# A change to a kernel

A Trainium2 kernel in Tile. Each change is traced through the code before it is run; then its result is given, and at the end why.

## The inputs

From the reference program:

~~~python
D_MODEL = 1024
BATCH = 1
SEQ = 128
DEPTH = 2
DEC_BATCH = 1
DEC_SEQ = 1024
PAST_LEN = 256
GRID_W = 64
N_MIXERS = 2
N_GLA_LAYERS = (DEPTH + N_MIXERS - 1) // N_MIXERS
N_FNET_LAYERS = DEPTH // N_MIXERS
GLA_HEADS = 4
GLA_QK = D_MODEL // 2
GLA_V = D_MODEL
GLA_DK = GLA_QK // GLA_HEADS
GLA_DV = GLA_V // GLA_HEADS
GATE_RANK = 16
GATE_TAU = 16.0
CHUNK = 64
GLA_IN = 2 * GLA_QK + 2 * GLA_V + 2 * GATE_RANK
FNET_GROUPS = 4
FNET_GW = D_MODEL // FNET_GROUPS
FFN_DIM = 2816
CONV_W = 3
EPS = 1e-6
kernel_name = "hybrid_gla_fnet_diffusion_step"
_drawn_inputs = setup_inputs
def setup_inputs(seed: int = 0) -> dict:
    key = jax.random.key(seed)
    ks = jax.random.split(key, 24)
    f32 = jnp.float32
    nrm = lambda k, shape, s: jax.random.normal(k, shape, f32) * s
    D = D_MODEL
    return {
        'x_prompt': nrm(ks[0], (BATCH, SEQ, D), 1.0),
        'x_sample': nrm(ks[1], (DEC_BATCH, DEC_SEQ, D), 1.0),
        'state_gla': nrm(ks[2], (DEC_BATCH, N_GLA_LAYERS, 2, GLA_HEADS, GLA_DK, GLA_DV), 0.5),
        'c': nrm(ks[3], (DEC_BATCH, D), 1.0),
        'c_ctx': nrm(ks[4], (D,), 1.0),
        'norm_mix_g': 1.0 + nrm(ks[5], (DEPTH, D), 0.02),
        'norm_ffn_g': 1.0 + nrm(ks[6], (DEPTH, D), 0.02),
        'w_mod': nrm(ks[7], (DEPTH, D, 6 * D), 0.5 * D ** -0.5),
        'b_mod': nrm(ks[8], (DEPTH, 6 * D), 0.02),
        'gla_w_in': nrm(ks[9], (N_GLA_LAYERS, D, GLA_IN), D ** -0.5),
        'gla_w_g2': nrm(ks[10], (N_GLA_LAYERS, 2, GATE_RANK, GLA_QK), GATE_RANK ** -0.5),
        'gla_b_g': nrm(ks[11], (N_GLA_LAYERS, 2, GLA_QK), 0.1),
        'gla_norm_g': 1.0 + nrm(ks[12], (N_GLA_LAYERS, GLA_DV), 0.02),
        'gla_w_o': nrm(ks[13], (N_GLA_LAYERS, GLA_V, D), GLA_V ** -0.5),
        'fnet_w_in': nrm(ks[14], (N_FNET_LAYERS, D, D), D ** -0.5),
        'fnet_w_o': nrm(ks[15], (N_FNET_LAYERS, D, D), D ** -0.5),
        'ffn_w_up': nrm(ks[16], (DEPTH, D, 2 * FFN_DIM), D ** -0.5),
        'ffn_conv_w': nrm(ks[17], (DEPTH, CONV_W, FFN_DIM), CONV_W ** -0.5),
        'ffn_conv_b': nrm(ks[18], (DEPTH, FFN_DIM), 0.02),
        'ffn_w_down': nrm(ks[19], (DEPTH, FFN_DIM, D), FFN_DIM ** -0.5),
        'final_norm_g': 1.0 + nrm(ks[20], (D,), 0.02),
    }
def setup_inputs(seed=0):
    import zlib
    import numpy as np
    out = dict(_drawn_inputs(seed))
    spreads = {}
    factors = {'state_gla': 8.0,
     'norm_ffn_g': 7.225,
     'gla_norm_g': 8.0,
     'ffn_conv_b': 8.0,
     'final_norm_g': 2.946}
    for name, (base, spread) in spreads.items():
        noise = np.random.default_rng([zlib.crc32(name.encode()), seed]).standard_normal(out[name].shape)
        drawn = base * np.exp(spread * noise) if base else spread * noise
        out[name] = __import__('jax').numpy.asarray(drawn.astype(out[name].dtype))
    for name, factor in factors.items():
        out[name] = (out[name] * factor).astype(out[name].dtype)
    return out
~~~

## The kernel

This version passes the check below. Parts that the changes do not touch are left out, as marked.

~~~python
import numpy as np
import concourse.bass as bass
import concourse.tile as tile
from concourse import mybir
F32 = mybir.dt.float32
F32R = mybir.dt.float32r
I32 = mybir.dt.int32
U8 = mybir.dt.uint8
AF = mybir.ActivationFunctionType
ALU = mybir.AluOpType
PSUM = bass.MemoryType.PSUM
DRAM = bass.MemoryType.DRAM
P = 128
D = 1024
KT = D // P
LAT = 1024
CTX = 128
T = LAT + CTX
CH = 384
NCH = 3
FFN = 2816
NF = FFN // P
H = 4
EPS = 1e-6
TAU = 16.0
LEVELS = (64, 32, 16, 8, 4, 2, 1)
NP2 = 258 + 256
EXP_SET = "natural_log_exp_and_others"
DBG = None
def trunk(tc, a, o):
    nc = tc.nc
    V, S, G, PE = nc.vector, nc.scalar, nc.gpsimd, nc.tensor
    from contextlib import ExitStack
    ctx = ExitStack()
    con = ctx.enter_context(tc.tile_pool(name="con", bufs=1))
    sb = ctx.enter_context(tc.tile_pool(name="sb", bufs=1))
    pp = ctx.enter_context(tc.tile_pool(name="pp", bufs=1, space=PSUM))
    dr = ctx.enter_context(tc.tile_pool(name="dr", bufs=1, space=DRAM))
    def page(name, dt=F32):
        return sb.tile([P, 2 * T], dt, tag="u", bufs=14, name=name)
    def t15(name, dt=F32):
        return sb.tile([P, CH], dt, tag="t", bufs=5, name=name)
    def t30(name, dt=F32):
        return sb.tile([P, 2, CH], dt, tag="m3", bufs=5, name=name)
    def mm_ps(name):
        return pp.tile([P, 512], F32, tag="mm", bufs=4, name=name)
    def at_ps(name):
        return pp.tile([P, 512], F32, tag="at", bufs=4, name=name)
    def cols(ch):
        return slice(ch * CH, (ch + 1) * CH)
    def parts(ch):
        return [(slice(0, CH), 0)] if ch < 2 else [(slice(0, LAT - 2 * CH), 0), (slice(LAT - 2 * CH, CH), 1)]
    def raw_w(src, n, name):
        raw = sb.tile([P, 1032], F32, tag="wr", bufs=2, name=name)
        nc.sync.dma_start(raw[:, :n], src)
        return raw
    def split(raw, n, name):
        hi = sb.tile([P, 1032], F32R, tag="wh", bufs=6, name=name + "h")
        lo = sb.tile([P, 1032], F32R, tag="wh", bufs=6, name=name + "l")
        S.activation(hi[:, :n], raw[:, :n], AF.Copy)
        G.tensor_tensor(lo[:, :n], raw[:, :n], hi[:, :n].bitcast(F32), op=ALU.subtract)
        return hi, lo
    def weight(src, n, name):
        with tc.high_priority():
            return split(raw_w(src, n, name), n, name)
    def mm3(ps, whl, xhl, first, last):
        (wh, wl), (xh, xl) = whl, xhl
        PE.matmul(ps, lhsT=wh, rhs=xh, start=first, stop=False)
        PE.matmul(ps, lhsT=wh, rhs=xl, start=False, stop=False)
        PE.matmul(ps, lhsT=wl, rhs=xh, start=False, stop=last)
    def const(name, shape, dt=F32, src=None):
        t = con.tile(shape, dt, name=name)
        if src is not None:
            nc.sync.dma_start(t, src)
        return t
    cs = const("cs", [P, KT, 32], src=a["cc"])
    sel = const("sel", [P, 8], src=a["sel"])
# ... lines 78 to 80 left out
    ident = const("ident", [P, P], src=a["ident"])
    bmod = const("bmod", [P, 2, 6, 8], src=a["bmod"])
    gains = const("gains", [P, 5, KT], src=a["gains"])
    b_g = const("b_g", [P, 2, H], src=a["b_g"])
# ... lines 85 to 88 left out
    mraw = sb.tile([P, 1032], F32, tag="wr", bufs=2, name="mraw")
    nc.sync.dma_start(mraw[:, :len(LEVELS) * P], a["mask"])
    V.tensor_copy(mask.rearrange("p l i -> p (l i)"), mraw[:, :len(LEVELS) * P])
    nones = const("nones", [P, P])
# ... lines 93 to 95 left out
    mean = const("mean", [P, 2])
    V.memset(mean, 1.0 / D)
    epsc = const("epsc", [P, 1])
    V.memset(epsc, EPS)
    reset = const("reset", [P, CH])
    V.memset(reset, 1.0)
    V.memset(reset.rearrange("p (c i) -> p c i", i=P)[:, :, 0:1], 0.0)
    modT = const("modT", [P, 2, 6, 8, 2])
    scA = const("scA", [P, 4, 8, 2])
    def mod_pair(l, jp, get):
        ps = at_ps(f"mod{l}{jp}")
        for k in range(KT):
            w = get(k)
            for g in range(4):
                PE.matmul(ps[32 * g:32 * g + 32, :], lhsT=cs[:, k, :], rhs=w[g],
                          start=(k == 0), stop=(k == KT - 1), tile_position=(0, 32 * g))
        row = sb.tile([P, 2, CH], F32, tag="m3", bufs=5, name=f"mrow{l}{jp}")
        row = row.rearrange("p a b -> p (a b)")[:, :512]
        S.activation(row, ps, AF.Copy)
        pt = at_ps(f"modt{l}{jp}")
        for s4 in range(4):
            PE.matmul(pt[:, s4 * 8:s4 * 8 + 8], lhsT=row[:, s4 * P:(s4 + 1) * P], rhs=sel, start=True, stop=True)
        pv = pt[:, :32].rearrange("p (s g c) -> p g s c", s=4, g=4)
        for jj in range(2):
            j = 2 * jp + jj
            bv = bmod[:, l, j, :].rearrange("p (g s) -> p g s", g=2)[:, :, :, None].to_broadcast([P, 2, 4, 2])
            V.tensor_tensor(modT[:, l, j].rearrange("p (g s) c -> p g s c", g=2),
                            pv[:, 2 * jj:2 * jj + 2], bv, op=ALU.add)
    def mod_ring(l, jp):
        def get(k):
            ws = [raw_w(a["wmod"][l, 2 * jp + jj, k], 1024, f"wm{l}{jp}{k}{jj}") for jj in range(2)]
            return [ws[g // 2][:, (g % 2) * 512:(g % 2) * 512 + 512] for g in range(4)]
        mod_pair(l, jp, get)
    def scale_of(i, l, j):
        V.scalar_tensor_tensor(scA[:, i], modT[:, l, j], 1.0, gains[:, i, :, None].to_broadcast([P, 8, 2]),
                               op0=ALU.add, op1=ALU.mult)
        return lambda m, c: scA[:, i, m, c:c + 1]
    def vec(l, j):
        return lambda m, c: modT[:, l, j, m, c:c + 1]
    def rstd(X, ch):
        acc = t15(f"acc{ch}")
        for m in range(KT):
            if m == 0:
                S.activation(acc, X(m, ch), AF.Square)
            else:
                sq = t15(f"sq{ch}")
                S.activation(sq, X(m, ch), AF.Square)
                V.tensor_tensor(acc, acc, sq, op=ALU.add)
        ps = at_ps(f"var{ch}")
        for c in range(3):
            PE.matmul(ps[:, 2 * c:2 * c + 2], lhsT=acc[:, c * P:(c + 1) * P], rhs=mean, start=True, stop=True)
        v = sb.tile([P, 3, 4], F32, tag="nw", bufs=2, name=f"nw{ch}")
        half, y, w = (v[:, :, i] for i in range(3))
        V.tensor_scalar(w, ps[:, :6].rearrange("p (c two) -> p c two", two=2)[:, :, 0], EPS, None, op0=ALU.add)
        V.tensor_scalar(half, w, 0.5, None, op0=ALU.mult)
        V.tensor_scalar(y.bitcast(I32), w.bitcast(I32), 1, None, op0=ALU.logical_shift_right)
        V.tensor_scalar(y.bitcast(I32), y.bitcast(I32), -1, 0x5F3759DF, op0=ALU.mult, op1=ALU.add)
        for _ in range(3):
            V.tensor_tensor(w, y, y, op=ALU.mult)
# ... lines 155 to 162 left out
    def norm_split(X, ch, A, B, Hp):
        pr = rstd(X, ch)
        for m in range(KT):
            hi, lo = Hp[m][:, ch * CH:(ch + 1) * CH], Hp[m][:, T + ch * CH:T + (ch + 1) * CH]
            u = t15(f"u{ch}")
            for s, c in parts(ch):
                V.scalar_tensor_tensor(u[:, s], X(m, ch)[:, s], A(m, c), pr[:, s], op0=ALU.mult, op1=ALU.mult)
                S.activation(hi[:, s], u[:, s], AF.Identity, bias=B(m, c))
                V.scalar_tensor_tensor(lo[:, s], u[:, s], B(m, c), hi[:, s].bitcast(F32),
                                       op0=ALU.add, op1=ALU.subtract)
    def xpages(name):
        pages = [page(f"{name}{i}") for i in range(4)]
        def X(m, ch):
            return pages[m // 2][:, (m % 2) * T + ch * CH:(m % 2) * T + (ch + 1) * CH]
        def whole(m):
            return pages[m // 2][:, (m % 2) * T:(m % 2) * T + T]
        return pages, X, whole
    def load_x(pages, src):
        for i in range(4):
            nc.sync.dma_start(pages[i].rearrange("p (m t) -> p m t", m=2),
                              src[2 * i:2 * i + 2].rearrange("m p t -> p m t"))
    def hcol(Hp, k, ch):
        return Hp[k][:, ch * CH:(ch + 1) * CH], Hp[k][:, T + ch * CH:T + (ch + 1) * CH]
    xp, X, _ = xpages("x")
    load_x(xp, a["xT"])
    def get0(k):
        w = page(f"wm0_{k}")
        nc.sync.dma_start(w[:, :2048].rearrange("p (j n) -> p j n", j=2), a["wmod"][0, 0:2, k].rearrange("j p n -> p j n"))
        return [w[:, g * 512:(g + 1) * 512] for g in range(4)]
    mod_pair(0, 0, get0)
    Hp = [page(f"h{k}", F32R) for k in range(KT)]
    A, B = scale_of(0, 0, 1), vec(0, 0)
    for ch in range(NCH):
        norm_split(X, ch, A, B, Hp)
    W3 = sb.tile([P, 2, 512], F32R, tag="w4", bufs=1, name="W3")[:96]
    w3r = sb.tile([P, 1032], F32, tag="wr", bufs=2, name="w3r")
    nc.sync.dma_start(w3r[:96, :1024], a["wg2"])
    w3f = W3.rearrange("p z n -> p (z n)")
    S.activation(w3f, w3r[:96, :1024], AF.Copy)
    V.tensor_tensor(w3f[64:96], w3r[64:96, :1024], w3f[64:96].bitcast(F32), op=ALU.subtract)
    def proj(whl, evict, n=P, name="pj"):
        for ch in range(NCH):
            ps = mm_ps(f"{name}{ch}")
            for k in range(KT):
                mm3(ps[:n, :CH], [w[:, k * n:(k + 1) * n] for w in whl], hcol(Hp, k, ch), k == 0, k == KT - 1)
            evict(ch, ps)
    G3 = sb.tile([P, T], F32R, tag="g4", bufs=1, name="G3")[:96]
    def ev_glr(ch, ps):
        S.activation(G3[:, cols(ch)], ps[:96, :CH], AF.Copy)
        V.tensor_tensor(G3[32:64, cols(ch)], ps[32:64, :CH], G3[32:64, cols(ch)].bitcast(F32), op=ALU.subtract)
    proj(weight(a["wglr"], KT * 96, "wglr"), ev_glr, n=96, name="glr")
    ot_dram = [dr.tile([2, P, T], F32, name=f"ot{h}") for h in range(3)]
    FB = T
    def gla_qk(h):
        qk = page(f"qk{h}")
        proj(weight(a["wqkvr"][h, 1], 1024, f"wk{h}"),
             lambda ch, ps: V.tensor_copy(qk[:, cols(ch)], ps[:, :CH]), name="pk")
        proj(weight(a["wqkvr"][h, 0], 1024, f"wq{h}"),
             lambda ch, ps: S.activation(qk[:, T + ch * CH:T + (ch + 1) * CH], ps[:, :CH], AF.Copy,
                                         scale=float(P) ** -0.5), name="pq")
        return qk
    def gla_gates(h):
        bb = page(f"bb{h}")
        for ch in range(NCH):
            for z in range(2):
                ps = mm_ps(f"lg{z}")
                PE.matmul(ps[:, :CH], lhsT=W3[:, z, h * P:(h + 1) * P], rhs=G3[:, cols(ch)], start=True, stop=True)
                e, m = t15("ge"), t15("gm")
                bias = b_g[:, z, h:h + 1]
                S.activation(e, ps[:, :CH], AF.Abs, bias=bias)
                V.tensor_scalar(m, ps[:, :CH], bias, 0.0, op0=ALU.add, op1=ALU.min)
                S.activation(e, e, AF.Exp, scale=-1.0)
                S.activation(e, e, AF.Ln, bias=1.0)
                V.tensor_tensor(m, m, e, op=ALU.subtract)
                out = bb[:, z * FB + ch * CH:z * FB + (ch + 1) * CH]
                if z == 0:
                    V.tensor_tensor_scan(out, reset, m, 0.0, op0=ALU.mult, op1=ALU.add)
                else:
                    V.tensor_tensor_scan(out[:, ::-1], reset, m[:, ::-1], 0.0, op0=ALU.mult, op1=ALU.add)
        return bb
    def gla_v(h):
        v = page(f"v{h}")
        whl = [weight(a["wqkvr"][h, 2 + i], 1024, f"wv{h}{i}") for i in range(2)]
        for c in range(9):
            ps = mm_ps(f"pv{c}")
            for k in range(KT):
                wh, wl = (w[:, (k % 4) * 256:(k % 4) * 256 + 256] for w in whl[k // 4])
                xh, xl = Hp[k][:, c * P:(c + 1) * P], Hp[k][:, T + c * P:T + (c + 1) * P]
                mm3(ps[:, :256], (xh, xl), (wh, wl), k == 0, k == KT - 1)
            S.activation(v[:, c * 256:(c + 1) * 256], ps[:, :256], AF.Copy)
        return v
    def gla_r(h):
        r = page(f"r{h}")
        for i in range(2):
            proj(weight(a["wqkvr"][h, 4 + i], 1024, f"wr{h}{i}"),
                 lambda ch, ps: S.activation(r[:, i * T + ch * CH:i * T + (ch + 1) * CH], ps[:, :CH], AF.Copy),
                 name="pr")
        with tc.tile_critical():
            S.activation(r, r, AF.Silu)
            S.preload_act_table_set(EXP_SET)
        return r
    def view(t, off, *dims):
        return bass.AP(tensor=t.tensor, offset=t.offset + off, ap=[list(t.ap[0]), *[list(d) for d in dims]])
    def new_state(z, h, ps):
        st = sb.tile([P, 256], F32, tag="sb", bufs=5, name="ns")
        V.tensor_copy(st, ps[:, :256])
        nc.sync.dma_start(o["state"][z, h], st)
    def khat(qk, bb, z, cg):
        e = t15("ke")
        ref = view(bb, z * FB + cg * CH + (P - 1 if z == 0 else 0), [P, 3], [0, P])
        b = bb[:, z * FB + cg * CH:z * FB + (cg + 1) * CH]
        V.tensor_tensor(e.rearrange("p (c i) -> p c i", i=P), ref, b.rearrange("p (c i) -> p c i", i=P), op=ALU.subtract)
        S.activation(e, e, AF.Exp, scale=1.0 / TAU)
        G.tensor_tensor(e, e, qk[:, cols(cg)], op=ALU.mult)
        ps = at_ps("kt")
        for c in range(3):
            PE.transpose(ps[:, c * P:(c + 1) * P], e[:, c * P:(c + 1) * P], ident)
        kt = sb.tile([P, CH], F32, tag="kt", bufs=2, name="kt")
        S.activation(kt, ps[:, :CH], AF.Copy)
        return kt
    def kv(kt, v, c):
        ps = at_ps("kv")
        PE.matmul(ps[:, :256], lhsT=kt[:, (c % 3) * P:(c % 3 + 1) * P], rhs=v[:, c * 256:(c + 1) * 256],
                  start=True, stop=True)
        return ps
    def attention(h, qk, bb, v, r):
        dec = sb.tile([P, 2, 9], F32, tag="dec", bufs=2, name="dec")
        S.activation(dec, view(bb, P - 1, [FB - P + 1, 2], [P, 9]), AF.Exp, scale=1.0 / TAU)
        sf = page(f"sf{h}")
        nc.sync.dma_start(sf[:, :256], a["state"][0, h])
        for cg in range(3):
            kt = khat(qk, bb, 0, cg)
            for c in range(3 * cg, 3 * cg + 3):
                if c == 7:
                    continue
                ps = kv(kt, v, c)
                if c == 8:
                    new_state(0, h, ps)
                else:
                    V.scalar_tensor_tensor(sf[:, (c + 1) * 256:(c + 2) * 256], sf[:, c * 256:(c + 1) * 256],
                                           dec[:, 0, c:c + 1], ps[:, :256], op0=ALU.mult, op1=ALU.add)
        s_b = sb.tile([P, 256], F32, tag="sb", bufs=5, name="sb")
        nc.sync.dma_start(s_b, a["state"][1, h])
        sbs = {7: s_b}
        for cg in (2, 1, 0):
            kt = khat(qk, bb, 1, cg)
            for c in range(3 * cg + 2, 3 * cg - 1, -1):
                if c == 0:
                    continue
                ps = kv(kt, v, c)
                if c == 8:
                    new_state(1, h, ps)
                else:
                    s_n = sb.tile([P, 256], F32, tag="sb", bufs=5, name="sb")
                    V.scalar_tensor_tensor(s_n, sbs[c], dec[:, 1, c:c + 1], ps[:, :256], op0=ALU.mult, op1=ALU.add)
                    sbs[c - 1] = s_n
            att = t15("A")
            ps = at_ps("lv")
            for c in range(3):
                s = cg * CH + c * P
                PE.matmul(ps[:, c * P:(c + 1) * P], lhsT=qk[:, s:s + P], rhs=qk[:, T + s:T + s + P], start=True, stop=True)
            S.activation(att, ps[:, :CH], AF.Copy, scale=2.0)
            for li, s in enumerate(LEVELS):
                nb = CH // (2 * s)
                base = cg * CH
                e, kq = t30("le"), t30("lkq")
                ref = view(bb, base + s - 1, [2 * s, nb], [FB + 1, 2], [0, s])
                if s > 1:
                    V.tensor_tensor(view(e, 0, [2 * s, nb], [s, 2], [1, s]), ref,
                                    view(bb, base, [2 * s, nb], [FB + s, 2], [1, s]), op=ALU.subtract)
                V.tensor_tensor(view(e, CH + s, [2 * s, nb], [-s, 2], [1, s]),
                                view(bb, base + s, [2 * s, nb], [FB - s, 2], [1, s]), ref, op=ALU.subtract)
                if s > 1:
                    S.activation(e, e, AF.Exp, scale=1.0 / TAU)
                    V.tensor_tensor(kq, e, view(qk, base, [T, 2], [1, CH]), op=ALU.mult)
                    kk, kb = kq, 0
                else:
                    S.activation(e[:, 1], e[:, 1], AF.Exp, scale=1.0 / TAU)
                    V.tensor_tensor(kq[:, 1], e[:, 1], qk[:, T + base:T + base + CH], op=ALU.mult)
                    kk, kb = qk, base
                ps = at_ps("lv")
                for c in range(3):
                    PE.matmul(ps[:, c * P:(c + 1) * P], lhsT=view(kk, kb + c * P, [1, P]),
                              rhs=kq[:, 1, c * P:(c + 1) * P], start=True, stop=True)
                V.copy_predicated(att.rearrange("p (c i) -> p c i", i=P),
                                  mask[:, li, None, :].to_broadcast([P, 3, P]),
                                  ps[:, :CH].rearrange("p (c i) -> p c i", i=P))
            qb = t30("qb")
            S.activation(qb, view(bb, cg * CH, [FB, 2], [1, CH]), AF.Exp, scale=1.0 / TAU)
            V.tensor_tensor(qb, qb, view(qk, T + cg * CH, [0, 2], [1, CH]), op=ALU.mult)
            po = [at_ps(f"o{d}") for d in range(2)]
            for d in range(2):
                for c in range(3):
                    cc = 3 * cg + c
                    out = po[d][:, c * P:(c + 1) * P]
                    PE.matmul(out, lhsT=v[:, cc * 256 + d * P:cc * 256 + (d + 1) * P], rhs=att[:, c * P:(c + 1) * P],
                              start=True, stop=(cc == 8))
                    if cc < 8:
                        PE.matmul(out, lhsT=sf[:, cc * 256 + d * P:cc * 256 + (d + 1) * P],
                                  rhs=qb[:, 0, c * P:(c + 1) * P], start=False, stop=False)
                        PE.matmul(out, lhsT=sbs[cc][:, d * P:(d + 1) * P],
                                  rhs=qb[:, 1, c * P:(c + 1) * P], start=False, stop=True)
            sq0, sq1 = t15("os0"), t15("os1")
            S.activation(sq0, po[0][:, :CH], AF.Square)
            S.activation(sq1, po[1][:, :CH], AF.Square)
            V.tensor_tensor(sq0, sq0, sq1, op=ALU.add)
            ps = at_ps("ov")
            PE.matmul(ps[:, :CH], lhsT=o256, rhs=sq0, start=True, stop=True)
            S.activation(sq1, ps[:, :CH], AF.Ln, bias=epsc[:, 0:1])
# ... lines 372 to 384 left out
    def split_ot(h, d, cg, src):
        if (h, d) not in ots:
            ots[h, d] = page(f"ot{h}{d}", F32R)
        hi = ots[h, d][:, cols(cg)]
        lo = ots[h, d][:, T + cg * CH:T + (cg + 1) * CH]
        S.activation(hi, src, AF.Copy)
        V.tensor_tensor(lo, src, hi.bitcast(F32), op=ALU.subtract)
    def load_ot(h):
        for cg in range(3):
            raw = t30("otr")
            nc.sync.dma_start(raw, ot_dram[h][:, :, cols(cg)].rearrange("d p t -> p d t"))
            for d in range(2):
                split_ot(h, d, cg, raw[:, d])
    def w_out(hs, X):
        gate = vec(0, 2)
        for m2 in range(4):
            whl = weight(a["gwo"][hs[0] // 2, m2], 1024, f"wo{hs[0]}{m2}")
            for mi in range(2):
                m = 2 * m2 + mi
                for ch in range(NCH):
                    ps = mm_ps(f"wo{ch}")
                    for k in range(4):
                        q = mi * 512 + k * P
                        t = ots[hs[k // 2], k % 2]
                        mm3(ps[:, :CH], [w[:, q:q + P] for w in whl],
                            (t[:, cols(ch)], t[:, T + ch * CH:T + (ch + 1) * CH]), k == 0, k == 3)
                    for s, c in parts(ch):
                        x = X(m, ch)[:, s]
                        V.scalar_tensor_tensor(x, ps[:, s], gate(m, c), x, op0=ALU.mult, op1=ALU.add)
    qk, bb = gla_qk(0), gla_gates(0)
    v = gla_v(0)
    for h in range(H):
        r = gla_r(h)
        attention(h, qk, bb, v, r)
        if h == 0:
            mod_ring(0, 1)
            mod_ring(0, 2)
        if h < 3:
            qk, bb = gla_qk(h + 1), gla_gates(h + 1)
            v = gla_v(h + 1)
    xp, X, Xw = xpages("x1")
    load_x(xp, a["xT"])
    load_ot(0)
    load_ot(1)
    w_out((0, 1), X)
    load_ot(2)
    w_out((2, 3), X)
    if DBG:
        DBG("gla", tc, X)
    def ffn(l, X):
        Hp = [page(f"fh{l}{k}", F32R) for k in range(KT)]
        A, B = scale_of(2 * l + 1, l, 4), vec(l, 3)
        for ch in range(NCH):
            norm_split(X, ch, A, B, Hp)
        gate = vec(l, 5)
        for fb in range(0, NF, 2):
            hid, wds = [], []
            for f in (fb, fb + 1):
                hd = page(f"hid{l}{f % 2}", F32R)
                hid.append(hd)
                wa = weight(a["wup"][l, f, 0], 1024, f"wa{l}_{f}")
                wg = weight(a["wup"][l, f, 1], 1024, f"wg{l}_{f}")
                w0, w1, w2 = (convw[:, l, i, f:f + 1] for i in range(3))
                for ch in range(NCH):
                    pa, pg = mm_ps("pa"), mm_ps("pg")
                    for w, ps in ((wa, pa), (wg, pg)):
                        for k in range(KT):
                            mm3(ps[:, :CH], [x[:, k * P:(k + 1) * P] for x in w], hcol(Hp, k, ch), k == 0, k == KT - 1)
                    t = t15("cv")
                    S.activation(t, pa[:, :CH], AF.Identity, bias=convb[:, l, f:f + 1], scale=w1)
                    av = pa[:, :CH].rearrange("p (r i) -> p r i", i=64)
                    tv = t.rearrange("p (r i) -> p r i", i=64)
                    V.scalar_tensor_tensor(tv[:, :, 1:], av[:, :, :-1], w0, tv[:, :, 1:], op0=ALU.mult, op1=ALU.add)
                    V.scalar_tensor_tensor(tv[:, :, :-1], av[:, :, 1:], w2, tv[:, :, :-1], op0=ALU.mult, op1=ALU.add)
                    if ch == 2:
                        b = LAT - 2 * CH + 64
                        V.scalar_tensor_tensor(t[:, b:b + 1], pa[:, b - 1:b], w0, t[:, b:b + 1], op0=ALU.mult, op1=ALU.add)
                        V.scalar_tensor_tensor(t[:, b - 1:b], pa[:, b:b + 1], w2, t[:, b - 1:b], op0=ALU.mult, op1=ALU.add)
                    S.activation(t, t, AF.Silu)
                    V.tensor_tensor(t, t, pg[:, :CH], op=ALU.mult)
                    hi, lo = hd[:, cols(ch)], hd[:, T + ch * CH:T + (ch + 1) * CH]
                    S.activation(hi, t, AF.Copy)
                    V.tensor_tensor(lo, t, hi.bitcast(F32), op=ALU.subtract)
            wds = [weight(a["wdn"][l, f], 1024, f"wd{l}_{f}") for f in (fb, fb + 1)]
            for ch in range(NCH):
                for m in range(KT):
                    ps = at_ps("pd")
                    for i in range(2):
                        mm3(ps[:, :CH], [x[:, m * P:(m + 1) * P] for x in wds[i]],
                            (hid[i][:, cols(ch)], hid[i][:, T + ch * CH:T + (ch + 1) * CH]), i == 0, i == 1)
                    for s, c in parts(ch):
                        x = X(m, ch)[:, s]
                        V.scalar_tensor_tensor(x, ps[:, s], gate(m, c), x, op0=ALU.mult, op1=ALU.add)
    ffn(0, X)
    if DBG:
        DBG("ffn0", tc, X)
    wprime = [dr.tile([KT, P, NP2], F32, name=f"wp{i}") for i in range(2)]
    def fold_weights():
        csh, csl = None, None
        for g in range(4):
            if g % 2 == 0:
                raw = raw_w(a["dft_c"], 516, f"dc{g}")
                cl = sb.tile([P, 1032], F32R, tag="wh", bufs=6, name=f"dcs{g}")
                S.activation(cl[:, :516], raw[:, :516], AF.Copy)
                G.tensor_tensor(cl[:, 516:], raw[:, :516], cl[:, :516].bitcast(F32), op=ALU.subtract)
            ws = [split(raw_w(a["fwinT"][g, i], 1024, f"fw{g}{i}"), 1024, f"fw{g}{i}") for i in range(2)]
            for f in range(KT):
                ps = mm_ps(f"wp{f}")
                for i in range(2):
                    mm3(ps[:, :258], [w[:, f * P:(f + 1) * P] for w in ws[i]],
                        (cl[:, i * 258:(i + 1) * 258], cl[:, 516 + i * 258:516 + (i + 1) * 258]), i == 0, i == 1)
                t = t15(f"wpt{f}")
                V.tensor_copy(t[:, :258], ps[:, :258])
                gg = g % 2
                wp = wprime[g // 2][f]
                nc.sync.dma_start(wp[:, gg * P:(gg + 1) * P], t[:, 0:P])
                nc.sync.dma_start(wp[:, 256 + gg:257 + gg], t[:, P:P + 1])
                nc.sync.dma_start(wp[:, 258 + gg * P:258 + (gg + 1) * P], t[:, 130:258])
    mod_ring(1, 0)
    mod_ring(1, 1)
    mod_ring(1, 2)
    fold_weights()
    xs_dram = dr.tile([KT, P, T], F32, name="xs")
    A, B = scale_of(2, 1, 1), vec(1, 0)
    hp = [page(f"fn{i}") for i in range(4)]
    for ch in range(NCH):
        pr = rstd(X, ch)
        for m in range(KT):
            hv = hp[m // 2][:, (m % 2) * T + ch * CH:(m % 2) * T + (ch + 1) * CH]
            for s, c in parts(ch):
                V.scalar_tensor_tensor(hv[:, s], X(m, ch)[:, s], A(m, c), pr[:, s], op0=ALU.mult, op1=ALU.mult)
                S.activation(hv[:, s], hv[:, s], AF.Identity, bias=B(m, c))
    for i in range(4):
        nc.sync.dma_start(xs_dram[2 * i:2 * i + 2].rearrange("m p t -> p m t"), xp[i].rearrange("p (m t) -> p m t", m=2))
    fp = []
    for m in range(KT):
        u = hp[m // 2][:, (m % 2) * T:(m % 2) * T + T]
        f = page(f"fo{m}", F32R)
        d, s = t30("fd"), t30("fs")
        d, s = (x.rearrange("p a b -> p (a b)") for x in (d, s))
        V.tensor_tensor(d[:, :512], u[:, 0:512], u[:, 512:1024], op=ALU.subtract)
        G.tensor_tensor(s[:, :512], u[:, 0:512], u[:, 512:1024], op=ALU.add)
        w, w2 = t30("fw"), t30("fw2")
        w, w2 = (x.rearrange("p a b -> p (a b)") for x in (w, w2))
        V.tensor_copy(w[:, 0:1], d[:, 0:1])
# ... lines 530 to 534 left out
        G.tensor_copy(w[:, 640:768], u[:, LAT:T])
        V.tensor_tensor(w2[:, 0:255], d[:, 1:256], d[:, 257:512][:, ::-1], op=ALU.add)
        V.tensor_copy(w2[:, 255:256], d[:, 256:257])
        V.tensor_tensor(w2[:, 256:383], d[:, 513:640], d[:, 641:768][:, ::-1], op=ALU.add)
        V.tensor_copy(w2[:, 383:384], d[:, 640:641])
        for src, n, off in ((w, 768, 0), (w2, 384, 768)):
            S.activation(f[:, off:off + n], src[:, :n], AF.Copy)
            V.tensor_tensor(f[:, T + off:T + off + n], src[:, :n], f[:, off:off + n].bitcast(F32), op=ALU.subtract)
        fp.append(f)
    cos_rows = [0, 128, 256, 384, 512, 640]
    sin_rows = [768, 896, 1024, 384, 512, 640]
    nyq = sb.tile([P, T], F32R, tag="g4", bufs=1, name="nyq")
    V.memset(nyq.bitcast(F32), 0.0)
    nyq = nyq.rearrange("p (i j r) -> p i j r", i=6, j=2)
    pqs = []
    for pr_ in range(2):
        dat = [page(f"dat{i}", F32R) for i in range(3)]
        def dv(tt, typ, lohi, g):
            off = (tt % 2) * 1024 + typ * 512 + lohi * 256 + g * P
            return dat[tt // 2][:, off:off + P]
        for typ in range(2):
            rows = (cos_rows, sin_rows)[typ]
            n = (258, 256)[typ]
            pss = [(mm_ps if i < 4 else at_ps)(f"st{i}") for i in range(6)]
            for k2 in range(4):
                src = wprime[pr_][2 * k2:2 * k2 + 2, :, typ * 258:typ * 258 + n].rearrange("k p n -> p k n")
                with tc.high_priority():
                    raw = sb.tile([P, 1032], F32, tag="wr", bufs=2, name="wpr")
                    nc.sync.dma_start(raw[:, :2 * n].rearrange("p (k n) -> p k n", k=2), src)
                    whl = split(raw, 2 * n, "wp")
                for kk in range(2):
                    k = 2 * k2 + kk
                    for i in range(6):
                        mm3(pss[i][:, :n], (fp[k][:, rows[i]:rows[i] + P], fp[k][:, T + rows[i]:T + rows[i] + P]),
                            [w[:, kk * n:(kk + 1) * n] for w in whl], k == 0, k == KT - 1)
            for i in range(6):
                off = (i % 2) * 1024 + typ * 512
                hi, lo = dat[i // 2][:, off:off + 256], dat[i // 2][:, off + 256:off + 512]
                S.activation(hi, pss[i][:, :256], AF.Copy)
                V.tensor_tensor(lo, pss[i][:, :256], hi.bitcast(F32), op=ALU.subtract)
                if typ == 0:
                    src = pss[i][:, None, 256:258].to_broadcast([P, 3, 2])
                    nv = [nyq[:, i, j].rearrange("p (r c) -> p r c", r=3)[:, :, 2 * pr_:2 * pr_ + 2] for j in range(2)]
                    V.tensor_copy(nv[0], src)
                    V.tensor_tensor(nv[1], src, nv[0].bitcast(F32), op=ALU.subtract)
        pq = [page(f"pq{pr_}{i}", F32R) for i in range(3)]
        pqs.append(pq)
        def pqv(pq, g, typ, hl, half):
            i = (g * 2 + typ) * 4 + hl * 2 + half
            return pq[i // 6][:, (i % 6) * CH:(i % 6 + 1) * CH]
# ... lines 585 to 614 left out
    wny = sb.tile([P, D], F32R, tag="w4", bufs=1, name="wny")[:96]
    raw = sb.tile([P, 1032], F32, tag="wr", bufs=2, name="wnyr")
# ... lines 617 to 620 left out
    for m in range(KT):
        with tc.high_priority():
            raw = raw_w(a["fwo"][m], 1024, f"fo{m}")
            whl = [sb.tile([P, 1032], F32R, tag="wh", bufs=6, name=f"fw{i}") for i in range(2)]
# ... lines 625 to 635 left out
        for typ, ps in ((0, psA), (1, psB)):
# ... lines 637 to 667 left out
def _levels():
    i = np.arange(P)
    out = np.zeros((P, len(LEVELS), P), np.float32)
    for n, s in enumerate(LEVELS):
        b = i // (2 * s)
        h = (i // s) % 2
        out[:, n] = (b[:, None] == b[None]) & (h[:, None] != h[None])
    return out
def _dft():
# ... lines 677 to 681 left out
    dft_c = c.reshape(2, P, 258).transpose(1, 0, 2).reshape(P, 516)
    def cs(l, lp, L):
        ang = 2 * np.pi * ((l[:, None] * lp[None]) % L) / L
        return np.cos(ang), -np.sin(ang)
    def lay(x):
        return x.reshape(-1, P, x.shape[1]).transpose(1, 0, 2).reshape(P, -1)
# ... lines 688 to 709 left out
    sel = z((P, 8), np.float32)
# ... lines 711 to 725 left out
    def kmaj(x):
        return x.reshape(KT, P, -1).transpose(1, 0, 2).reshape(P, -1)
    tiles = z((H, 6, P, 1024), np.float32)
    for h in range(H):
        tiles[h, 0] = kmaj(w[:, h * P:(h + 1) * P])
        tiles[h, 1] = kmaj(w[:, 512 + h * P:512 + (h + 1) * P])
        v = kmaj(w[:, 1024 + h * 256:1024 + (h + 1) * 256])
        tiles[h, 2], tiles[h, 3] = v[:, :1024], v[:, 1024:]
# ... lines 734 to 759 left out
_OUTS = {"yT": (KT, P, T), "state": (2, H, P, 256)}
def build(arrays):
    import concourse.bacc as bacc
    nc = bacc.Bacc("TRN2", target_bir_lowering=False, num_devices=1)
    ins = {n: nc.dram_tensor(f"in_{n}", x.shape, mybir.dt.from_np(x.dtype), kind="ExternalInput").ap()
           for n, x in arrays.items()}
    outs = {n: nc.dram_tensor(f"out_{n}", s, F32, kind="ExternalOutput").ap() for n, s in _OUTS.items()}
    with tile.TileContext(nc) as tc:
        trunk(tc, ins, outs)
    return nc
def kernel(**inputs):
    from concourse.bass_utils import run_bass_kernel_spmd
    arrays = layouts(inputs)
    nc = build(arrays)
    r = run_bass_kernel_spmd(nc, [{f"in_{n}": x for n, x in arrays.items()}], core_ids=[0])
    y = r.results[0]["out_yT"].reshape(D, T).T
    st = r.results[0]["out_state"].reshape(1, 1, 2, H, P, 256)
    return (np.ascontiguousarray(y[LAT:]).reshape(1, CTX, D), np.ascontiguousarray(y[:LAT]).reshape(1, LAT, D), np.ascontiguousarray(st))
~~~

## The check

Each version is built for the chip and then run in the instruction-level simulator with its race detector on. The run must end, and the outputs must be finite and agree with the reference within bounds. A version can fail by a data race, a semaphore race, a deadlock, NaN or inf, wrong values, a read of memory that it has not written, or a refusal by the build. The simulator fills memory that was never written with NaN and refuses most reads of bytes that still belong to an earlier tile. Tile gives a tile its slot at its first write; tiles of one tag take their slots in the order in which the code first writes them, while other ready work may be reordered; a deadlock over slots is found when the kernel is built. The race detector takes semaphore waits and drains, with what follows from them, as order. Queue order serves between TensorE's matmuls and transposes, except in the row-tile case below; on another engine it does not order a compute instruction's write after an earlier compute instruction's read, whatever the distance. It also counts as data races, when nothing orders them, two engines on one PSUM bank and 32-partition quadrant, reads included; two matmuls from different row tiles of one tiling mode into one bank and quadrant; and two Pool instructions in which different Q7 cores both read or both write the same 16 partitions, the cores being counted from each operand's start partition. A wait on an engine's compute instruction covers its earlier compute instructions. Most reads of SBUF or PSUM bytes last written under another tensor's name are refused, padding included.

## Change 1, to the kernel above

~~~diff
--- before.py
+++ after.py
@@ -1,3 +1,4 @@
+from contextlib import ExitStack, contextmanager
 import numpy as np
 import concourse.bass as bass
 import concourse.tile as tile
@@ -30,7 +31,6 @@
 def trunk(tc, a, o):
     nc = tc.nc
     V, S, G, PE = nc.vector, nc.scalar, nc.gpsimd, nc.tensor
-    from contextlib import ExitStack
     ctx = ExitStack()
     con = ctx.enter_context(tc.tile_pool(name="con", bufs=1))
     sb = ctx.enter_context(tc.tile_pool(name="sb", bufs=1))
@@ -41,9 +41,9 @@
     def t15(name, dt=F32):
         return sb.tile([P, CH], dt, tag="t", bufs=5, name=name)
     def t30(name, dt=F32):
-        return sb.tile([P, 2, CH], dt, tag="m3", bufs=5, name=name)
+        return sb.tile([P, 2, CH], dt, tag="m3", bufs=4, name=name)
     def mm_ps(name):
-        return pp.tile([P, 512], F32, tag="mm", bufs=4, name=name)
+        return pp.tile([P, 512], F32, tag="mm", bufs=3, name=name)
     def at_ps(name):
         return pp.tile([P, 512], F32, tag="at", bufs=4, name=name)
     def cols(ch):
@@ -102,30 +102,45 @@
     V.memset(reset.rearrange("p (c i) -> p c i", i=P)[:, :, 0:1], 0.0)
     modT = const("modT", [P, 2, 6, 8, 2])
     scA = const("scA", [P, 4, 8, 2])
-    def mod_pair(l, jp, get):
-        ps = at_ps(f"mod{l}{jp}")
-        for k in range(KT):
-            w = get(k)
-            for g in range(4):
-                PE.matmul(ps[32 * g:32 * g + 32, :], lhsT=cs[:, k, :], rhs=w[g],
-                          start=(k == 0), stop=(k == KT - 1), tile_position=(0, 32 * g))
-        row = sb.tile([P, 2, CH], F32, tag="m3", bufs=5, name=f"mrow{l}{jp}")
-        row = row.rearrange("p a b -> p (a b)")[:, :512]
-        S.activation(row, ps, AF.Copy)
-        pt = at_ps(f"modt{l}{jp}")
-        for s4 in range(4):
-            PE.matmul(pt[:, s4 * 8:s4 * 8 + 8], lhsT=row[:, s4 * P:(s4 + 1) * P], rhs=sel, start=True, stop=True)
-        pv = pt[:, :32].rearrange("p (s g c) -> p g s c", s=4, g=4)
-        for jj in range(2):
-            j = 2 * jp + jj
-            bv = bmod[:, l, j, :].rearrange("p (g s) -> p g s", g=2)[:, :, :, None].to_broadcast([P, 2, 4, 2])
-            V.tensor_tensor(modT[:, l, j].rearrange("p (g s) c -> p g s c", g=2),
-                            pv[:, 2 * jj:2 * jj + 2], bv, op=ALU.add)
-    def mod_ring(l, jp):
-        def get(k):
-            ws = [raw_w(a["wmod"][l, 2 * jp + jj, k], 1024, f"wm{l}{jp}{k}{jj}") for jj in range(2)]
-            return [ws[g // 2][:, (g % 2) * 512:(g % 2) * 512 + 512] for g in range(4)]
-        mod_pair(l, jp, get)
+    def mod_steps(l, js, get):
+        for j in js:
+            ps = pp.tile([P, 256], F32, tag="md", bufs=1, name=f"mod{l}{j}")
+            for k in range(KT):
+                w = get(l, j, k)
+                for g in range(4):
+                    PE.matmul(ps[32 * g:32 * g + 32, :], lhsT=cs[:, k, :], rhs=w[:, g * 256:(g + 1) * 256],
+                              start=(k == 0), stop=(k == KT - 1), tile_position=(0, 32 * g))
+                yield
+            row = t15(f"mrow{l}{j}")
+            S.activation(row[:, :256], ps, AF.Copy)
+            pt = pp.tile([P, 256], F32, tag="md", bufs=1, name=f"modt{l}{j}")
+            for h in range(2):
+                PE.matmul(pt[:, h * 8:h * 8 + 8], lhsT=row[:, h * P:(h + 1) * P], rhs=sel, start=True, stop=True)
+            bv = bmod[:, l, j, :].rearrange("p (g s) -> p g s", s=2)[:, :, :, None].to_broadcast([P, 4, 2, 2])
+            V.tensor_tensor(modT[:, l, j].rearrange("p (g s) c -> p g s c", s=2),
+                            pt[:, :16].rearrange("p (s g c) -> p g s c", s=2, g=4), bv, op=ALU.add)
+            yield
+    def mod_tile(l, j, k):
+        w = sb.tile([P, D], F32, tag="wm", bufs=1, name=f"wm{l}{j}{k}")
+        nc.sync.dma_start(w, a["wmod"][l, j, k])
+        return w
+    queue = []
+    def tick(n=1):
+        for _ in range(n):
+            while queue:
+                try:
+                    next(queue[0])
+                    break
+                except StopIteration:
+                    queue.pop(0)
+    def finish():
+        while queue:
+            tick()
+    @contextmanager
+    def later(n):
+        tc.cur_priority = tc.cur_priority + n
+        yield
+        tc.cur_priority = tc.cur_priority - n
     def scale_of(i, l, j):
         V.scalar_tensor_tensor(scA[:, i], modT[:, l, j], 1.0, gains[:, i, :, None].to_broadcast([P, 8, 2]),
                                op0=ALU.add, op1=ALU.mult)
@@ -185,11 +200,16 @@
         return Hp[k][:, ch * CH:(ch + 1) * CH], Hp[k][:, T + ch * CH:T + (ch + 1) * CH]
     xp, X, _ = xpages("x")
     load_x(xp, a["xT"])
-    def get0(k):
-        w = page(f"wm0_{k}")
-        nc.sync.dma_start(w[:, :2048].rearrange("p (j n) -> p j n", j=2), a["wmod"][0, 0:2, k].rearrange("j p n -> p j n"))
-        return [w[:, g * 512:(g + 1) * 512] for g in range(4)]
-    mod_pair(0, 0, get0)
+    def first_tiles(l, j, k):
+        if k % 2 == 0:
+            w = page(f"wm{j}{k}")
+            nc.sync.dma_start(w[:, :2048].rearrange("p (k n) -> p k n", k=2),
+                              a["wmod"][l, j, k:k + 2].rearrange("k p n -> p k n"))
+            first_tiles.w = w
+        return first_tiles.w[:, (k % 2) * 1024:(k % 2 + 1) * 1024]
+    queue.append(mod_steps(0, (1, 0), first_tiles))
+    finish()
+    queue.append(mod_steps(0, (2, 3, 4, 5), mod_tile))
     Hp = [page(f"h{k}", F32R) for k in range(KT)]
     A, B = scale_of(0, 0, 1), vec(0, 0)
     for ch in range(NCH):
@@ -206,6 +226,7 @@
             for k in range(KT):
                 mm3(ps[:n, :CH], [w[:, k * n:(k + 1) * n] for w in whl], hcol(Hp, k, ch), k == 0, k == KT - 1)
             evict(ch, ps)
+            tick()
     G3 = sb.tile([P, T], F32R, tag="g4", bufs=1, name="G3")[:96]
     def ev_glr(ch, ps):
         S.activation(G3[:, cols(ch)], ps[:96, :CH], AF.Copy)
@@ -250,6 +271,8 @@
                 xh, xl = Hp[k][:, c * P:(c + 1) * P], Hp[k][:, T + c * P:T + (c + 1) * P]
                 mm3(ps[:, :256], (xh, xl), (wh, wl), k == 0, k == KT - 1)
             S.activation(v[:, c * 256:(c + 1) * 256], ps[:, :256], AF.Copy)
+            if c % 3 == 2:
+                tick()
         return v
     def gla_r(h):
         r = page(f"r{h}")
@@ -264,7 +287,7 @@
     def view(t, off, *dims):
         return bass.AP(tensor=t.tensor, offset=t.offset + off, ap=[list(t.ap[0]), *[list(d) for d in dims]])
     def new_state(z, h, ps):
-        st = sb.tile([P, 256], F32, tag="sb", bufs=5, name="ns")
+        st = sb.tile([P, 256], F32, tag="sb", bufs=4, name="ns")
         V.tensor_copy(st, ps[:, :256])
         nc.sync.dma_start(o["state"][z, h], st)
     def khat(qk, bb, z, cg):
@@ -301,7 +324,7 @@
                 else:
                     V.scalar_tensor_tensor(sf[:, (c + 1) * 256:(c + 2) * 256], sf[:, c * 256:(c + 1) * 256],
                                            dec[:, 0, c:c + 1], ps[:, :256], op0=ALU.mult, op1=ALU.add)
-        s_b = sb.tile([P, 256], F32, tag="sb", bufs=5, name="sb")
+        s_b = sb.tile([P, 256], F32, tag="sb", bufs=4, name="sb")
         nc.sync.dma_start(s_b, a["state"][1, h])
         sbs = {7: s_b}
         for cg in (2, 1, 0):
@@ -313,7 +336,7 @@
                 if c == 8:
                     new_state(1, h, ps)
                 else:
-                    s_n = sb.tile([P, 256], F32, tag="sb", bufs=5, name="sb")
+                    s_n = sb.tile([P, 256], F32, tag="sb", bufs=4, name="sb")
                     V.scalar_tensor_tensor(s_n, sbs[c], dec[:, 1, c:c + 1], ps[:, :256], op0=ALU.mult, op1=ALU.add)
                     sbs[c - 1] = s_n
             att = t15("A")
@@ -325,25 +348,25 @@
             for li, s in enumerate(LEVELS):
                 nb = CH // (2 * s)
                 base = cg * CH
-                e, kq = t30("le"), t30("lkq")
+                e = t30("le")
                 ref = view(bb, base + s - 1, [2 * s, nb], [FB + 1, 2], [0, s])
                 if s > 1:
-                    V.tensor_tensor(view(e, 0, [2 * s, nb], [s, 2], [1, s]), ref,
+                    G.tensor_tensor(view(e, 0, [2 * s, nb], [s, 2], [1, s]), ref,
                                     view(bb, base, [2 * s, nb], [FB + s, 2], [1, s]), op=ALU.subtract)
                 V.tensor_tensor(view(e, CH + s, [2 * s, nb], [-s, 2], [1, s]),
                                 view(bb, base + s, [2 * s, nb], [FB - s, 2], [1, s]), ref, op=ALU.subtract)
                 if s > 1:
                     S.activation(e, e, AF.Exp, scale=1.0 / TAU)
-                    V.tensor_tensor(kq, e, view(qk, base, [T, 2], [1, CH]), op=ALU.mult)
-                    kk, kb = kq, 0
+                    G.tensor_tensor(e[:, 0], e[:, 0], qk[:, base:base + CH], op=ALU.mult)
+                    kk, kb = e, 0
                 else:
                     S.activation(e[:, 1], e[:, 1], AF.Exp, scale=1.0 / TAU)
-                    V.tensor_tensor(kq[:, 1], e[:, 1], qk[:, T + base:T + base + CH], op=ALU.mult)
                     kk, kb = qk, base
+                V.tensor_tensor(e[:, 1], e[:, 1], qk[:, T + base:T + base + CH], op=ALU.mult)
                 ps = at_ps("lv")
                 for c in range(3):
                     PE.matmul(ps[:, c * P:(c + 1) * P], lhsT=view(kk, kb + c * P, [1, P]),
-                              rhs=kq[:, 1, c * P:(c + 1) * P], start=True, stop=True)
+                              rhs=e[:, 1, c * P:(c + 1) * P], start=True, stop=True)
                 V.copy_predicated(att.rearrange("p (c i) -> p c i", i=P),
                                   mask[:, li, None, :].to_broadcast([P, 3, P]),
                                   ps[:, :CH].rearrange("p (c i) -> p c i", i=P))
@@ -414,14 +437,13 @@
     qk, bb = gla_qk(0), gla_gates(0)
     v = gla_v(0)
     for h in range(H):
-        r = gla_r(h)
+        with later(400):
+            r = gla_r(h)
         attention(h, qk, bb, v, r)
-        if h == 0:
-            mod_ring(0, 1)
-            mod_ring(0, 2)
         if h < 3:
             qk, bb = gla_qk(h + 1), gla_gates(h + 1)
             v = gla_v(h + 1)
+    finish()
     xp, X, Xw = xpages("x1")
     load_x(xp, a["xT"])
     load_ot(0)
@@ -465,6 +487,7 @@
                     hi, lo = hd[:, cols(ch)], hd[:, T + ch * CH:T + (ch + 1) * CH]
                     S.activation(hi, t, AF.Copy)
                     V.tensor_tensor(lo, t, hi.bitcast(F32), op=ALU.subtract)
+                    tick()
             wds = [weight(a["wdn"][l, f], 1024, f"wd{l}_{f}") for f in (fb, fb + 1)]
             for ch in range(NCH):
                 for m in range(KT):
@@ -475,6 +498,7 @@
                     for s, c in parts(ch):
                         x = X(m, ch)[:, s]
                         V.scalar_tensor_tensor(x, ps[:, s], gate(m, c), x, op0=ALU.mult, op1=ALU.add)
+    queue.append(mod_steps(1, range(6), mod_tile))
     ffn(0, X)
     if DBG:
         DBG("ffn0", tc, X)
@@ -500,9 +524,7 @@
                 nc.sync.dma_start(wp[:, gg * P:(gg + 1) * P], t[:, 0:P])
                 nc.sync.dma_start(wp[:, 256 + gg:257 + gg], t[:, P:P + 1])
                 nc.sync.dma_start(wp[:, 258 + gg * P:258 + (gg + 1) * P], t[:, 130:258])
-    mod_ring(1, 0)
-    mod_ring(1, 1)
-    mod_ring(1, 2)
+    finish()
     fold_weights()
     xs_dram = dr.tile([KT, P, T], F32, name="xs")
     A, B = scale_of(2, 1, 1), vec(1, 0)
@@ -555,7 +577,7 @@
         for typ in range(2):
             rows = (cos_rows, sin_rows)[typ]
             n = (258, 256)[typ]
-            pss = [(mm_ps if i < 4 else at_ps)(f"st{i}") for i in range(6)]
+            pss = [(mm_ps if i < 3 else at_ps)(f"st{i}") for i in range(6)]
             for k2 in range(4):
                 src = wprime[pr_][2 * k2:2 * k2 + 2, :, typ * 258:typ * 258 + n].rearrange("k p n -> p k n")
                 with tc.high_priority():
~~~

### Trace

1. Hunks in order.
 - Imports move to module level and `contextmanager` is added.
 - `t30` goes from 5 to 4 slots of tag "m3"; `mm_ps` goes from 4 to 3 PSUM slots.
 - `mod_pair`/`mod_ring` become the generator `mod_steps`, with a new PSUM tag "md" (1 slot), `row` in tag "t", and a new SBUF tag "wm" (1 slot). `tick`, `finish` and `later` are added.
 - `get0` becomes `first_tiles`, using "u" pages; j = 1, 0 run at once and j = 2..5 are queued.
 - `tick()` goes into `proj`, `gla_v` and `ffn`.
 - Tag "sb" goes from 5 to 4 slots.
 - The level loop drops `kq`, works in place in `e`, and moves two operations to Pool.
 - `gla_r` runs under `later(400)`; the `mod_ring` calls become `finish()`.
 - `pss` uses 3 mm and 3 at slots.

2. Space. PSUM: mm 3 + at 4 + md 1 = 8 banks, since a [P,256] tile pads to one bank. The Trainium skill's PSUM page gives 8 banks per partition, so it fits exactly. SBUF: m3 loses 3072 B, sb loses 1024 B, wm adds 4096 B. Net change 0.

3. Does `mod_steps` map columns correctly? For one j, group g multiplies `w[:, g*256:(g+1)*256]` into partitions 32g..32g+31, so `row[32g+c, h*128+i]` is column g*256+h*128+i, that is m = 2g+h. `pt[:, h*8:h*8+8]` receives 8 columns ordered (g, c), as the old code's `"p (s g c) -> p g s c"` with g=4 reads `sel`. The new view has s=2, g=4, c=2 over 16 columns. The destination `"p (g s) c"` with s=2 gives m = 2g+s. `bmod` is split the same way and broadcast to [P,4,2,2]. First, middle and last: g=0,h=0 is m 0; g=2,h=1 is m 5; g=3,h=1 is m 7. The mapping holds.

4. Accumulation in "md". The four column tiles write disjoint quadrants of one bank, each with `start=(k == 0)`. The PSUM page clears bits per bank and quadrant, so groups do not disturb each other, even when other matmuls are interleaved between yields: those go to other banks. All start at row 0, so no two row tiles meet. `pt` needs the single md slot; `ps` is last read by `S.activation(row[:, :256], ps, AF.Copy)`, before it. The next j's `ps` follows the V add that reads `pt`. In `pt`, h=1's start clears bits of h=0 but nothing accumulates afterwards. All of `row[:, :256]` is written before being read.

5. `first_tiles`: k=0 loads `wmod[l, j, 0:2]` into columns 0..2047 of a page; k=0 returns 0:1024, k=1 returns 1024:2048 of the same page through `first_tiles.w`. k=6 and 7 likewise. Pages: 4 for x plus 8 for wm is 12 of 14; then `Hp` needs 8, and the wm pages have had their last matmul. `wmod[l, j, k:k+2]` has shape [2,P,1024], matching `"k p n -> p k n"`.

6. Is every modulation written before it is used? j=1 and j=0 complete in the first `finish()`, before `scale_of(0, 0, 1)`. j=2..5 are finished by the `finish()` before `load_x` and `w_out`, so `vec(0, 2)` and `scale_of(1, 0, 4)` read written bytes. Layer 1 is queued before `ffn(0, X)` and finished before `scale_of(2, 1, 1)`. `tick` pops on StopIteration and goes on, and ends on an empty queue; a later `ffn` call would tick an empty queue.

7. Can a tick starve tag "t" (5 slots)? At `tick()` in `proj` and `gla_v` no t tile of the caller is live. In `ffn` it follows the last read of `t` (`V.tensor_tensor(lo, t, ...)`). One `row` therefore always finds a slot. The single wm slot: a DMA write, four matmuls, then the next; no step needs two.

8. Tag "sb" with 4 slots. In program order: ns (z=0), 7, ns (z=1), 6, 5, then cg=2's output matmuls end 7 and 6. cg=1 then writes 4, 3, 2 while 5 is live: 5, 4, 3, 2 are exactly four. Its matmuls end 5, 4, 3. cg=0 writes 1 and 0 beside 2: three. At cg=2 the peak without the stored ns is 7, 6, 5, and ns slots free when their DMAs end. Nothing waits on a later instruction.

9. m3 with 4 slots. A level has one `e`; `qb` is one; `load_ot` holds one raw at a time. The FNet fold has d, s, w, w2 for each m: these four tiles fit the four slots. The next m's d takes a slot that this m's tiles free, whose reads are all in this m and need no fifth tile. Lines 530-534 are left out, as is the later use in 585-667; printed lines show no fifth.

10. mm with 3. `ffn` holds pa and pg: two. `pss` has 3 mm and 3 at, indices i<3 and 3..5; at has 4. typ 1's at tiles take the fourth slot and those freed by typ 0's evictions, which precede them. The other printed users hold one at a time. Lines 625-635, with psA and psB, are left out.

11. The level loop in place. s=64: nb=3. Pool writes offsets 128b+64j+i, b 0..2, j 0..1, i 0..63: all 0..383, that is `e[:, 0]`. VectorE writes CH+64+128b-64j+i: all of `e[:, 1]`. Then Exp over both, Pool multiplies `e[:, 0]` by q-side `qk[:, base:base+CH]` (keys), VectorE multiplies `e[:, 1]` by the T half. The old product used `view(qk, base, [T, 2], [1, CH])`, the same two halves. s=8: nb=24, blocks of 16, the same cover. s=1: `e[:, 0]` is unwritten, but Exp and the product touch only `e[:, 1]`, and `kk, kb = qk, base` feeds lhsT. No unwritten byte is read.

12. Are the Pool operands legal and ordered? All are SBUF fp32 with three free dimensions, partitions from 0 on 128 lanes, so each Q7 core stays on its own 16 partitions. The two Pool writes of `e[:, 0]` are separated by ScalarE's Exp, which waits on the first and is waited on by the second. PE reads `e` after both products; slot reuse follows the release, which depends on those matmuls. All these dependencies are semaphores that Tile draws from tile accesses, hand-built views included, since `view` keeps `t.tensor`.

13. Can `later(400)` make a cycle? It alters only priority; the addition and subtraction are balanced. `sf` follows `r` in tag "u", so its DMA waits for `r`'s first write, which depends on weights, Hp and mm slots of earlier code. With tags first written in code order, the oldest unfinished instruction can always proceed, as steps 7 to 10 show for the tags that they count. The Silu section stays atomic, ending with the EXP preload, and ticks lie outside it. The Trainium skill does not say anything of `tc.cur_priority`.

14. Weighing. No printed line gives a race, an unwritten read or a slot cycle. The tightest places include the four "sb" states in cg=1, just sufficient. The riskiest new access is Pool's in-place product on `e[:, 0]`, closed by `S.activation(e, e, AF.Exp, scale=1.0 / TAU)` between it and the first Pool write. What remains open is the left-out users of m3 and mm. The forecast is a pass.

Verdict before the run: it passes the check (chance of passing: 83 in 100).

### Result

The version passed the check.

## Why change 1 passed

A near version deadlocked:

~~~text
DeadlockException: Deadlock detected!
Tile wph_14172 (needed by I-14174, InstActivation from kernel.py::60) is waiting for a slot of tag 'wh' of pool 'sb' (bufs=6); all of that tag's slots are held by wph_14046, wph_14088, wph_14130, wpl_14047, wpl_14089, wpl_14131.
Tile wpr_14284 (needed by I-14285, InstDMACopy from kernel.py::585) is waiting for a slot of tag 'wr' of pool 'sb' (bufs=2); all of that tag's slots are held by wpr_14170, wpr_14242.
Tile st3_14041 (needed by I-14059, InstMatmult from kernel.py::68) is waiting for a slot of tag 'mm' of pool 'pp' (bufs=3); all of that tag's slots are held by st0_14038, st1_14039, st2_14040.
[cut]
~~~

From that version to this one:

~~~diff
--- before.py
+++ after.py
@@ -578,5 +578,5 @@
             rows = (cos_rows, sin_rows)[typ]
             n = (258, 256)[typ]
-            pss = [(mm_ps if i < 4 else at_ps)(f"st{i}") for i in range(6)]
+            pss = [(mm_ps if i < 3 else at_ps)(f"st{i}") for i in range(6)]
             for k2 in range(4):
                 src = wprime[pr_][2 * k2:2 * k2 + 2, :, typ * 258:typ * 258 + n].rearrange("k p n -> p k n")
~~~

The easiest place to break is the six-bank accumulation in the FNet stage. Each of `st0` to `st5` is opened at k = 0 and closed at `k == KT - 1`, so all six must hold slots at once while eight k steps pass.

The change cuts tag "mm" from 4 to 3 slots. The line `pss = [(mm_ps if i < 3 else at_ps)(f"st{i}") for i in range(6)]` then asks for three mm tiles and three of the four at slots.

The near version kept `i < 4`. Its message shows the result: `st3_14041` waits for tag 'mm' (bufs=3), whose slots are held by `st0_14038`, `st1_14039` and `st2_14040`. Those three are released only after their evictions, which need the later k steps. The last of those steps cannot run while `st3` has no slot, so `st3` never gets one.

The wait on 'wh' closes the cycle: three rounds' pairs fill its six slots, `wph_14172` is of the fourth round, and `st0` to `st2` cannot finish without that round. The wait on 'wr' is the backlog behind it. The weights of the loaded rounds hold their slots until the blocked matmuls read them, and `wph_14172` and `wpr_14284` queue behind.

That the build finds a deadlock over slots is stated in the check. That a tile holds its slot until its last accessor is how Tile releases tiles, and the message fits it. The old kernel was protected by four mm slots. Another tight tag holds too: four "sb" states in cg = 1.

On a chip. No chip run of this version is shown, and a pass in the simulator leaves that open.

The trace in hindsight. The forecast was right. Step 10 decided it: three mm and three at tiles against 3 and 4 slots.

Step 11 is false in "q-side `qk[:, base:base+CH]` (keys)": that half is the key half, since `gla_qk` writes the `wk` projection to `qk[:, cols(ch)]`; the queries start at T. Step 12 is false in "All are SBUF fp32 with three free dimensions": the product on `e[:, 0]` has one free dimension; only the subtraction has three. Neither touches the verdict.

Step 14 leaves mm out of "The tightest places", although `pss` fills it exactly. Steps 9 and 10 left users in unprinted lines open; the pass settles that no slot cycle arises there. Step 13's "oldest unfinished instruction can always proceed" was a guess about scheduling, and the pass agrees for this build only.

To carry over. When a change lowers a tag's slot count, count for every place that opens several accumulators at once how many tiles of that tag live together, and check that any split between tags was moved with the count.
